# A change to a kernel

A Trainium2 kernel in raw Bass for eight cores. Each change is traced through the code before it is run; then its result is given, and at the end why.

## The inputs

From the reference program:

~~~python
D_MODEL = 1024
BATCH = 1
SEQ = 512
DEPTH = 1
FOX_HEADS = 16
FOX_HEAD_DIM = 64
FOX_WIDTH = FOX_HEADS * FOX_HEAD_DIM
Q_BLOCK = 128
FORGET_BIAS_CENTER = 3.0
GLA_HEADS = 4
GLA_KEY_DIM = D_MODEL // 2
GLA_VAL_DIM = D_MODEL
GLA_HK = GLA_KEY_DIM // GLA_HEADS
GLA_HV = GLA_VAL_DIM // GLA_HEADS
GLA_GATE_RANK = 16
GLA_GATE_NORMALIZER = 16.0
GLA_CHUNK = 64
SPLIT_SIZES = (FOX_WIDTH, FOX_WIDTH, FOX_WIDTH, FOX_HEADS,
               GLA_KEY_DIM, GLA_KEY_DIM, GLA_VAL_DIM, GLA_GATE_RANK, GLA_VAL_DIM,
               D_MODEL, D_MODEL)
IN_COLS = int(sum(SPLIT_SIZES))
SPLIT_POINTS = tuple(int(p) for p in np.cumsum(SPLIT_SIZES)[:-1])
PEER_HEADS = 8
PEER_NKEYS = 128
PEER_N_EXPERTS = PEER_NKEYS * PEER_NKEYS
PEER_QDIM = 256
PEER_HALF = PEER_QDIM // 2
PEER_TOPK = 16
PEER_TOKEN_CHUNK = 128
ALPHA = (2.0 * DEPTH) ** 0.25
BETA = (8.0 * DEPTH) ** -0.25
LN_EPS = 1e-5
RMS_EPS = 1e-6
kernel_name = 'fox_gla_peer_deepnorm_hybrid'
def setup_inputs(seed: int = 0) -> dict:
    key = jax.random.key(seed)
    ks = jax.random.split(key, 20)
    D = D_MODEL
    def nrm(k, shape, scale):
        return jax.random.normal(k, shape, jnp.float32) * scale
    x = nrm(ks[0], (BATCH, SEQ, D), 1.0)
    col_scale = (1.0, 1.0, BETA, 1.0, 1.0, 1.0, BETA, 1.0, 1.0, 1.0, 1.0)
    col_vec = jnp.concatenate([jnp.full((n,), s, jnp.float32) for n, s in zip(SPLIT_SIZES, col_scale)])
    w_in = nrm(ks[1], (DEPTH, D, IN_COLS), D ** -0.5) * col_vec
    b_fgate = FORGET_BIAS_CENTER + nrm(ks[2], (DEPTH, FOX_HEADS), 0.5)
    w_gla_g2 = nrm(ks[3], (DEPTH, GLA_GATE_RANK, GLA_KEY_DIM), GLA_GATE_RANK ** -0.5)
    b_gla_g2 = nrm(ks[4], (DEPTH, GLA_KEY_DIM), 0.1)
    gla_norm_g = 1.0 + nrm(ks[5], (DEPTH, GLA_HV), 0.05)
    w_br_fox = nrm(ks[6], (DEPTH, FOX_WIDTH, D), FOX_WIDTH ** -0.5 * BETA)
    w_br_gla = nrm(ks[7], (DEPTH, GLA_VAL_DIM, D), GLA_VAL_DIM ** -0.5 * BETA)
    w_o = nrm(ks[8], (DEPTH, D, D), D ** -0.5 * BETA)
    ln1_g = 1.0 + nrm(ks[9], (DEPTH, D), 0.05)
    ln1_b = nrm(ks[10], (DEPTH, D), 0.02)
    peer_wq = nrm(ks[11], (DEPTH, D, PEER_HEADS * PEER_QDIM), D ** -0.5)
    peer_subkeys = nrm(ks[12], (DEPTH, PEER_HEADS, 2, PEER_NKEYS, PEER_HALF), PEER_HALF ** -0.5)
    peer_u = nrm(ks[13], (DEPTH, PEER_N_EXPERTS, D), D ** -0.5)
    peer_v = nrm(ks[14], (DEPTH, PEER_N_EXPERTS, D), BETA)
    ln2_g = 1.0 + nrm(ks[15], (DEPTH, D), 0.05)
    ln2_b = nrm(ks[16], (DEPTH, D), 0.02)
    return {'x': x, 'w_in': w_in, 'b_fgate': b_fgate, 'w_gla_g2': w_gla_g2, 'b_gla_g2': b_gla_g2,
            'gla_norm_g': gla_norm_g, 'w_br_fox': w_br_fox, 'w_br_gla': w_br_gla, 'w_o': w_o,
            'ln1_g': ln1_g, 'ln1_b': ln1_b, 'peer_wq': peer_wq, 'peer_subkeys': peer_subkeys,
            'peer_u': peer_u, 'peer_v': peer_v, 'ln2_g': ln2_g, 'ln2_b': ln2_b}
def setup_inputs(seed=0):
    import zlib
    import numpy as np
    out = dict(_drawn_inputs(seed))
    spreads = {}
    factors = {'b_gla_g2': 3.095, 'gla_norm_g': 2.897, 'ln2_b': 2.86}
    for name, (base, spread) in spreads.items():
        noise = np.random.default_rng([zlib.crc32(name.encode()), seed]).standard_normal(out[name].shape)
        drawn = base * np.exp(spread * noise) if base else spread * noise
        out[name] = __import__('jax').numpy.asarray(drawn.astype(out[name].dtype))
    for name, factor in factors.items():
        out[name] = (out[name] * factor).astype(out[name].dtype)
    return out
~~~

## The kernel

This version passes the check below. Parts that the changes do not touch are left out, as marked.

~~~python
from contextlib import ExitStack
import concourse.bass as bass
from concourse import mybir
F32 = mybir.dt.float32
F32R = mybir.dt.float32r
BF16 = mybir.dt.bfloat16
U32 = mybir.dt.uint32
ALU = mybir.AluOpType
ACT = mybir.ActivationFunctionType
AX_X = mybir.AxisListType.X
CORES = 8
P = 128
D = 1024
T = 512
OWN = T // CORES
PAST = T - OWN
TB = T // P
KD = D // P
HALF = 512
COLS = 256
PIECE = KD // 2 * COLS
FOX_HEADS, FOX_DIM = 16, 64
PAIRS = FOX_HEADS // 2
GLA_HEADS, GLA_DK, GLA_DV = 4, 128, 256
SUB = 32
SUBS = OWN // SUB
GATE_NORM = 16.0
RANK = 16
PEER_HEADS, NKEYS, TOPK = 8, 128, 16
HEAD_GROUPS = PEER_HEADS // 2
PICKS = HEAD_GROUPS * TOPK
ALPHA = 2.0 ** 0.25
LN_EPS = 1e-5
RMS_EPS = 1e-6
MASKED = -1e30
LARGEST = 3.0e38
DECAY_CAP = 1e17
KB = 1024
ORDER = [(chunk[:-1], int(chunk[-1])) for chunk in """
    gk0 gk1 gq1 gq0 fk0 fq1 fq0 fq2 fq3 fv0 gog0 gog1 gog2 gog3 fk1 gv0 gv1 gv2 gv3 fv1 zg0 zg1 fk2 zg2 zg3 bg3 bg2
    fv2 bg0 bg1 zf0 zf1 zf2 zf3 fk3 fv3 bf0 bf1 bf2 bf3 wo0 wo1 wo2 wo3 wq0 wq1 wq2 wq3 wq4 wq5 wq6 wq7""".split()]
BY_KEY, BY_ROW, WHOLE = ("gk", "fk"), ("fv",), "wq"
AT = {chunk: n for n, chunk in enumerate(ORDER)}
BY_HALVES = ("bf", "wo")
def fox_head(i, e):
    return 2 * (i - i % 2) + i % 2 + 2 * e
def pieces():
    order = []
    for name, i in ORDER:
        if name not in BY_HALVES:
            order += [(name, i, 0), (name, i, 1)]
        elif i == 0:
            order += [(name, chunk, half) for half in range(2) for chunk in range(D // COLS)]
    return order
PIECE_ORDER = pieces()
PIECES = len(PIECE_ORDER)
BEHIND = {
# ... lines 58 to 66 left out
GLA_TURN_BEFORE = 4
EXTRAS = [[(step[:-1], int(step[-1])) for step in BEHIND.get(name + str(i), "").split()] for name, i in ORDER]
def unit_of(name, i, blk=0):
    return (name, 2 * i + blk) if name in BY_KEY + BY_ROW else (name, i if name in ("wo", "wq") else i // 2)
def units():
    begun, first, last = {}, {}, {}
    for n, (name, i, half) in enumerate(PIECE_ORDER):
        for blk in range(2):
            unit = unit_of(name, i, blk)
            begun.setdefault(unit, len(begun))
            first.setdefault(unit, n)
            last[unit] = n
    return begun, first, last
UNIT, FIRST_PIECE, LAST_PIECE = units()
DONE_ORDER = sorted(UNIT, key=lambda unit: (LAST_PIECE[unit], unit[1]))
FOLD_KINDS = ("gog", "zf", "zg", "gv")
GATE_KINDS = ("bf", "bg")
ENDING = [[unit for unit in DONE_ORDER if LAST_PIECE[unit] // 2 == n] for n in range(len(ORDER))]
RING = 4
GV_END = 2 * AT["gv", 3] + 2
def behind_step(step):
    return 2 * next(n for n, steps in enumerate(EXTRAS) if (step, 0) in steps) + 2
KEY_VALUE = [n for n, (name, _, _) in enumerate(PIECE_ORDER) if name in BY_KEY + BY_ROW]
PART_OF = {n: j for j, n in enumerate(KEY_VALUE)}
KV_END = KEY_VALUE[-1] + 1
KV_NEAR_END = KEY_VALUE[-3] + 1
SPLIT = 4
AHEAD = 3
EARLIER = {("fv", 2): 1}
SPLIT_AT = [[n for n in KEY_VALUE[2:] if max(n // 2 - AHEAD - EARLIER.get(ORDER[n // 2], 0), 0) == chunk]
            for chunk in range(len(ORDER))]
ZF_END, BG_END, SCORED = (2 * max(AT[unit] for unit in AT if unit[0] == name) + 2 for name in ("zf", "bg", "fk"))
WQ_FROM, WQ_LATE = 2 * AT["wq", 0], 2 * AT["wq", 2]
ONCE = {16: 0, 20: 1, 24: 2, 28: 3, 112: 4, 116: 5, 120: 6, 124: 7, 68: 10, 72: 11, 76: 12, 200: 13, 64: 8}
ROWS_END, GATE_END, TURN_END, DIFF_END = 4, 8, 13, 14
LAST_ONES = (184, 188, 192, 200, 168, 172, 160, 164, 176, 180, 40, 44)
SLOTS = [(kb, 0, "once") for kb in ONCE]
# ... lines 104 to 113 left out
SLOT_KB = [kb for kb, _, _ in SLOTS]
def places():
    free = [since for _, since, _ in SLOTS]
    held = [None] * len(SLOTS)
    place, before = [], []
    for n in range(PIECES):
# ... lines 120 to 122 left out
            def order(s):
                kb, _, what = SLOTS[s]
                kept = kb in LAST_ONES
                barred = what == "once" or (kb <= 12 and n >= WQ_FROM) or (kept and 2 * AT["bf", 0] <= n < WQ_LATE)
                return barred, n >= WQ_LATE and not kept, free[s], s
            s = min(range(len(SLOTS)), key=order)
        place.append(s)
        before.append(held[s])
        held[s] = n
        free[s] = n + 1 - (2 * AHEAD if n in PART_OF and n > 2 * AHEAD else 0)
    return place, before
PLACE, BEFORE = places()
GATHERS = [(group, k) for group in range(HEAD_GROUPS) for k in range(TOPK)]
TILES, TILES_KB, TILE_KB = 14, 64, 8
PICKED_AT = {(0, 0): 1, (0, 1): 2, (0, 8): 3, (1, 0): 4, (2, 0): 5, (3, 0): 6}
BATCHES = [(group, first, first + 4) for group in range(HEAD_GROUPS) for first in range(0, TOPK, 4)]
APART = len(GATHERS) - 4
MOST = 4
ROUTED_FIRST = 2
ROUTE_BEFORE = {1: 2, 3: 3}
START_WARMING, WARMING = 3, 3
X1_BANK = (7, 5)
class Steps:
    def __init__(self, eng, sem):
        self.eng, self.sem, self.total = eng, sem, 0
    def did(self, instruction):
        instruction.then_inc(self.sem, 1)
        self.total += 1
        return self.total
    def then(self, instruction):
        self.did(instruction)
        self.eng.wait_ge(self.sem, self.total)
def decoder_layer(nc, xT, x_rows, x_own, key_bias, w_pieces, w_small, b_fgate, w_g2, b_g2, gla_g, ln1_cols, subkeys,
                  uv_tab, ln2_g, ln2_b, out):
    c8 = nc.dram_tensor("c8_scratch", (FOX_HEADS, T), F32).ap()
    uv_rows = uv_tab.rearrange("e (h d) -> (e h) d", h=2)
    with ExitStack() as ctx:
        ctx.enter_context(nc.allow_non_contiguous_dma(reason="small parameter loads"))
        def sem(name):
            return ctx.enter_context(nc.semaphore(name))
        origin = (nc.sbuf_base + 31) // 32 * 32
        def at(name, shape, dt, kb):
            size = 2 if dt == BF16 else 4
            for n in shape[1:]:
                size *= n
            start = origin + int(kb * KB)
            assert start + size <= 229344, (name, start + size)
            return nc.alloc_sbuf_tensor_at(name, shape, dt, offset=start)
        XRAW = at("xT_raw", [P, KD, T], F32, 0)
        FK = at("fox_kT", [P, PAIRS, T], F32, 0)
        RRAW = at("x_rows_raw", [P, TB, D], F32, 16)
        FV = at("fox_v", [P, TB, D], F32, 16)
        XH = at("xT_hi", [P, KD, T], F32R, 32)
        XL = at("xT_lo", [P, KD, T], F32R, 48)
        RH = at("x_rows_hi", [P, TB, D], F32R, 64)
        RL = at("x_rows_lo", [P, TB, D], F32R, 80)
        pr = [at(f"probs{b}", [P, T], F32, 64 + 2 * b) for b in range(2)]
        PT = [at(f"probsT{b}", [P, TB, P], F32, 68 + 2 * b) for b in range(2)]
        FS = at("foxT", [P, PAIRS, OWN], F32, 72)
        ZF = at("fox_gate", [P, D], F32, 76)
        ZG = at("gla_gate", [P, D], F32, 80)
        OG = at("out_gate", [OWN, D], F32, 84)
        GO = at("gla_rows", [OWN, D], F32, 88)
        BR = at("fox_rows_gated", [P, D], F32, 92)
        GK = at("gla_kT", [P, GLA_HEADS, T], F32, 96)
        BS = at("decay_sum", [P, GLA_HEADS, T], F32, 104)
        MG = at("gla_rows_gated", [P, D], F32, 96)
        WR = at("w_o_odd_rows", [OWN, D], F32, 100)
        gn_row = at("gla_norm_rows", [OWN, GLA_DV], F32, 92)
        squares = at("gla_squares", [OWN, D], F32, 104)
        GS = at("glaT", [P, KD, OWN], F32, 108)
# ... lines 194 to 196 left out
        AXS = at("gla_tokens", [P, GLA_HEADS, KD, OWN], F32, 112)
# ... lines 198 to 200 left out
        XS = at("x_ownT", [P, KD, OWN], F32, 184)
        BQ = at("fox_qT", [P, PAIRS, OWN], F32, 188)
        QR = at("q_rows", [P, D], F32, 192)
        GQR = at("gla_q_rows", [P, HALF], F32, 192)
# ... lines 205 to 212 left out
        ATH = at("gla_scores_hi", [P, TB, COLS], F32R, 96)
        ATL = at("gla_scores_lo", [P, TB, COLS], F32R, 100)
        cb = [at(f"c_rows{b}", [P, T], F32, 196 + 2 * b) for b in range(2)]
        ones = at("ones", [P, T], F32, 196)
        QT = at("q_tilde", [P, GLA_HEADS, OWN], F32, 200)
        QI = at("q_inter", [P, GLA_HEADS, OWN], F32, 201)
        KO = at("k_own", [P, SUBS, GLA_HEADS, OWN], F32, 202)
        fold_tmp = [at(f"fold_lo{b}", [OWN, HALF], F32, 200 + 2 * b) for b in range(2)]
        F4 = at("fold_by_4", [P, P], F32, 206.5)
        ident = at("ident", [P, P], F32, 204)
        FF = at("fold", [P, P], F32, 204.5)
# ... lines 224 to 239 left out
        ln_cols = at("ln_gain_bias_cols", [P, 2, KD], F32, 206.21875)
        MS = at("mergedT", [P, KD, OWN], F32, 32)
        XN = at("x_own_rows", [OWN, D], F32, 36)
        H1 = at("h1", [OWN, D], F32, 48)
        X1 = at("x1_rows", [P, D], F32, 52)
        X1T = at("x1T", [P, KD, OWN], F32, 56)
# ... lines 246 to 248 left out
        XA = at("x1_scaled", [P, HALF], F32, 36)
        Y = at("y", [P, HALF], F32, 38)
        stats2 = at("ln2_stats", [P, 2, 6], F32, 56)
        sk = at("subkeysT", [P, 2 * PEER_HEADS, NKEYS], F32, 24)
        PQ = [at(f"peer_q_rows{b}", [P, HALF], F32, 8 + 2 * b) for b in range(2)]
# ... lines 254 to 276 left out
        tiles = [at(f"gathered{s}", [P, 2 * D], F32, TILES_KB + TILE_KB * s) for s in range(TILES)]
        PS = [ctx.enter_context(nc.psum_tensor(f"bank{b}", [P, HALF], F32)) for b in range(8)]
        names = """
            consts_made x_first piece_first hi_first lo_first params_loaded kbias_loaded rows_loaded xh_made xl_made rh_made rl_made xs_made act_step
            dve_step misc_full misc_copied misc_folded pre_full gg_made ff_ln_made ff_min_made c8_made
            c8_stored g_abs_made g_ln_made g_min_made decay_made hi_made lo_made piece_used past_decay own_diff
            own_exp copied past_keys own_ready gq_full gq_read at_full at0_made ath_made atl_made ax_full ax_made
            fq_full bq_made s_full sneg_made exp_done p_normed t_full pt_made pv_full fox_made
            fv_made fold_lo fold_done sq_made ssq_var ssq_std gla_normed gates_ready gla_gated gt_full gs_made
            m_made mt_full ms_made wo_added h1_made z_made late_loaded x1r_full var_made std_made
            x1_made x1t_full sk_loaded qt_full qt_made sc_full sc_read best_made gate_exp idx_made gate_made gelu_made
            sel_made u_used v_used half_stats stats_shared xa_made gn_loaded ln2_loaded ln2_full ln2_made var2_made
            std2_made y_made y_stored x1t_act x1t_dve""".split()
        S = {name: sem(name) for name in names}
        x_loaded = [sem(f"x_loaded{part}") for part in range(4)]
        raw_loaded = [sem(f"raw_loaded{s}") for s in range(len(SLOTS) - len(ONCE) - 4)]
        raw_loaded += x_loaded + raw_loaded[0:len(ONCE)]
        loads_before = [0] * (len(SLOTS) - len(ONCE) - 4) + [1] * (4 + len(ONCE))
        cb_loaded = [sem(f"cb_loaded{b}") for b in range(2)]
        tile_loaded = [sem(f"tile_loaded{s}") for s in range(TILES)]
        v_loaded = [sem(f"v_loaded{s}") for s in range(len(GATHERS) - APART)]
        FOLD = {unit: n for n, unit in enumerate(u for u in DONE_ORDER if u[0] in FOLD_KINDS)}
        COPIED = {unit: n for n, unit in enumerate(u for u in DONE_ORDER if u[0] not in FOLD_KINDS + GATE_KINDS + BY_ROW)}
        GATED = {unit: n for n, unit in enumerate(u for u in DONE_ORDER if u[0] in GATE_KINDS)}
        def loaded(eng, n):
            earlier = [m for m in range(n) if PLACE[m] == PLACE[n]]
            eng.wait_ge(raw_loaded[PLACE[n]], 16 * (loads_before[PLACE[n]] + len(earlier) + 1))
        def gathered(eng, n):
            eng.wait_ge(tile_loaded[n % TILES], 16 * (n // TILES + 1))
        def gathered_v(eng, n):
            if n >= APART:
                eng.wait_ge(v_loaded[n - APART], 16)
            else:
                gathered(eng, n)
        def wait_unit(eng, unit):
            eng.wait_ge(S["piece_used"], LAST_PIECE[unit] + 1)
            return PS[UNIT[unit] % RING]
        def wait_read(eng, unit):
            name, i = unit
            if name in FOLD_KINDS:
                eng.wait_ge(S["fold_done"], FOLD[unit] + 1)
            elif name in GATE_KINDS:
                eng.wait_ge(S["m_made"], GATED[unit] + 1)
            elif name in BY_ROW:
                eng.wait_ge(S["fv_made"], i + 1)
            else:
                eng.wait_ge(S["copied"], COPIED[unit] + 1)
        block = ctx.enter_context(nc.Block())
        @block.sync
        def _(sp):
            def after(n):
# ... lines 328 to 330 left out
                if n == 2 * AT["wq", 1] + 1:
# ... lines 332 to 334 left out
                    for dst, src in ((XN[:, :], x_own), (ln_cols[:, :, :], ln1_cols)):
                        sp.dma_start(dst, src).then_inc(S["late_loaded"], 16)
                if n == PIECES - 1:
                    sp.wait_ge(S["piece_used"], max(m for m in range(PIECES) if SLOT_KB[PLACE[m]] in (0, 4)) + 1)
                    for j, src in enumerate((ln2_g, ln2_b)):
                        sp.dma_start(ln2_rows[:, j, :], src).then_inc(S["ln2_loaded"], 16)
            def load_x(part):
                k = slice(2 * part, 2 * part + 2)
                sp.dma_start(XRAW[:, k, :], xT.rearrange("(k p) t -> p k t", p=P)[:, k, :]).then_inc(x_loaded[part], 16)
            def load_first(half):
                c = slice(half * HALF, (half + 1) * HALF)
                sp.dma_start(XRAW[:, half, :], xT[half * P:(half + 1) * P, :]
                             ).then_inc(x_loaded[0] if half else S["x_first"], 16)
                sp.dma_start(raw[PLACE[0]][:, c], w_pieces[0, :, c]
                             ).then_inc(raw_loaded[PLACE[0]] if half else S["piece_first"], 16)
            for half in range(2):
                load_first(half)
            for n in range(1, PIECES):
# ... lines 353 to 363 left out
                if before in PART_OF:
                    sp.wait_ge(S["lo_made"], PART_OF[before] + 1)
                elif before is not None:
                    sp.wait_ge(S["piece_used"], before + 1)
                elif SLOTS[PLACE[n]][2] == "decay":
                    sp.wait_ge(S["decay_made"], 2 * GLA_HEADS)
# ... lines 370 to 391 left out
            sp.wait_ge(S["y_made"], 1)
            sp.dma_start(out[:, 0:HALF], Y[0:OWN, :]).then_inc(S["y_stored"], 16)
            sp.wait_ge(S["y_stored"], 32)
        CONSTS = 11 + 1 + 3 + 7 + 2 + 3
        ONES_MADE, ONE_MADE = 1, 2
        @block.gpsimd
        def _(pool):
# ... lines 399 to 405 left out
            made.did(pool.memset(maskT[:, :], 1.0))
            made.did(pool.memset(F4[:, :], 0.0))
            made.did(pool.memset(eps_col[:, :], LN_EPS))
            made.did(pool.memset(BS[:, :, OWN:OWN + 1], 0.0))
            made.then(pool.memset(ff_sum[:, OWN:OWN + 1], 0.0))
            def diagonal(m, base, cols):
                return pool.affine_select(out=m[:, :], in_=m[:, :], compare_op=ALU.not_equal, fill=1.0, base=base,
                                          pattern=[[-1, cols]], channel_multiplier=1)
            made.did(diagonal(ident, 0, P))
            for base in (0, OWN, -OWN):
                made.then(diagonal(FF, base, P))
            for base in range(-96, 97, 2 * RANK):
                made.then(diagonal(F4, base, P))
            for base in (0, OWN):
                made.then(diagonal(fold_bf, base, P))
            made.did(pool.affine_select(out=mask_bf[:, :], in_=mask_bf[:, :], compare_op=ALU.is_ge, fill=MASKED,
                                        base=0, pattern=[[-1, OWN]], channel_multiplier=1))
            made.did(pool.affine_select(out=maskT[0:OWN, :], in_=maskT[0:OWN, :], compare_op=ALU.is_ge, fill=0.0,
                                        base=0, pattern=[[1, OWN]], channel_multiplier=-1))
            made.did(pool.iota(iota[:, :], pattern=[[1, TOPK]], base=0, channel_multiplier=0,
                               allow_small_or_imprecise_dtypes=True))
            assert made.total == CONSTS
            for n, (g, k) in enumerate(GATHERS):
                if n < TILES:
                    start = TILES_KB + TILE_KB * n
                    here = [s for s, kb in enumerate(SLOT_KB) if start <= kb < start + TILE_KB]
                    last = max([m for m in range(PIECES) if PLACE[m] in here] + [KV_END])
                    pool.wait_ge(S["piece_used"], last + 1)
                else:
                    pool.wait_ge(S["v_used"], n - TILES + 1)
                if (g, k) in PICKED_AT:
                    pool.wait_ge(S["idx_made"], PICKED_AT[g, k])
                place = expert[:, g * TOPK + k:g * TOPK + k + 1]
                if n < APART:
                    pool.indirect_dma_start(out=tiles[n % TILES][:, :], out_offset=None, in_=uv_tab,
                                            in_offset=bass.IndirectOffsetOnAxis(ap=place, axis=0)
                                            ).then_inc(tile_loaded[n % TILES], 16)
                else:
                    pool.indirect_dma_start(out=tiles[n % TILES][:, 0:D], out_offset=None, in_=uv_rows,
                                            in_offset=bass.IndirectOffsetOnAxis(ap=row_of[:, 0, n - APART:n - APART + 1], axis=0)
                                            ).then_inc(tile_loaded[n % TILES], 16)
            for n in range(APART, len(GATHERS)):
                pool.indirect_dma_start(out=tiles[n % TILES][:, D:], out_offset=None, in_=uv_rows,
                                        in_offset=bass.IndirectOffsetOnAxis(ap=row_of[:, 1, n - APART:n - APART + 1], axis=0)
                                        ).then_inc(v_loaded[n - APART], 16)
        @block.scalar
        def _(act):
            steps = Steps(act, S["act_step"])
            def round_piece(n):
                loaded(act, n)
                j = PART_OF[n]
                if j >= SPLIT:
                    act.wait_ge(S["piece_used"], KEY_VALUE[j - SPLIT] + 1)
                act.activation(hi[j % SPLIT][:, :], raw[PLACE[n]][:, :], ACT.Copy).then_inc(S["hi_made"], 1)
            act.wait_ge(S["consts_made"], ONE_MADE)
            act.activation(spare[:, :], one_col[:, :], ACT.Copy)
            def round_half(half):
                c = slice(half * HALF, (half + 1) * HALF)
                if half:
                    loaded(act, 0)
                else:
                    act.wait_ge(S["piece_first"], 16)
                act.activation(hi[0][:, c], raw[PLACE[0]][:, c], ACT.Copy).then_inc(S["hi_made" if half else "hi_first"], 1)
# ... lines 469 to 480 left out
            def load_c(u):
                for e in range(2):
                    act.dma_start(cb[u % 2][e * OWN:(e + 1) * OWN, :], c8[fox_head(u, e):fox_head(u, e) + 1, :].to_broadcast([OWN, T])
                                  ).then_inc(cb_loaded[u % 2], 16)
            def evacuate(name, i):
# ... lines 486 to 495 left out
                elif name == "fq":
                    if i == 0:
                        act.wait_ge(S["gq_full"], 1)
                    act.activation(QR[:, i * HALF:(i + 1) * HALF], bank[:, :], ACT.Copy).then_inc(S["copied"], 1)
                elif name == "wo":
                    act.activation(WR[:, i * COLS:(i + 1) * COLS], bank[OWN:P, 0:COLS], ACT.Copy).then_inc(S["copied"], 1)
                elif name == "wq":
                    g, e = i // 2, i % 2
                    if g >= 2:
                        act.wait_ge(S["qt_full"], g - 1)
                    act.activation(PQ[g % 2][:, e * COLS:(e + 1) * COLS], bank[:, 0:COLS], ACT.Copy).then_inc(S["copied"], 1)
                elif name in FOLD_KINDS:
                    f = FOLD[name, i]
# ... lines 509 to 514 left out
            def extra(name, i):
# ... lines 516 to 547 left out
                elif name == "gla_scores":
                    act.wait_ge(S["at0_made"], 1)
                    act.activation(ATH[:, 1, :], PS[4][:, COLS:], ACT.Copy).then_inc(S["ath_made"], 1)
                    act.activation(ATH[:, 2:4, :], PS[5][:, :].rearrange("p (b c) -> p b c", b=2), ACT.Copy
                                   ).then_inc(S["ath_made"], 1)
# ... lines 553 to 594 left out
                elif name == "gates":
                    gate_rows, source, func = ((OG, "gog", ACT.Silu), (ZG, "zg", ACT.Sigmoid), (ZF, "zf", ACT.Sigmoid))[i]
                    act.wait_ge(S["fold_done"], FOLD[source, 1] + 1)
                    if i:
                        steps.then(act.activation(gate_rows[OWN:P, :], gate_rows[0:OWN, :], func))
                    act.activation(gate_rows[0:OWN, :], gate_rows[0:OWN, :], func).then_inc(S["gates_ready"], 1)
                elif name == "gla_turn":
# ... lines 602 to 604 left out
                elif name == "merged_turn":
                    act.wait_ge(S["mt_full"], i + 1)
                    act.activation(MS[:, 4 * i:4 * i + 4, :], PS[4 + i][:, 0:COLS].rearrange("p (k t) -> p k t", t=OWN),
                                   ACT.Copy).then_inc(S["ms_made"], 1)
                elif name == "wo_fold" and i == 0:
                    act.activation(spare[:, :], one_col[:, :], ACT.Sqrt)
                elif name == "x1":
                    act.wait_ge(S["var_made"], 1)
                    act.activation(rstd[0:OWN, :], mv[0:OWN, 1:2], ACT.Sqrt, bias=eps_col[0:OWN, 0:1]).then_inc(S["std_made"], 1)
                    act.wait_ge(S["late_loaded"], 32)
                    act.wait_ge(S["x1t_full"], 1)
                    for k in range(KD // 2):
                        act.activation(X1T[:, k, :], PS[4][:, k * OWN:(k + 1) * OWN], ACT.Identity,
                                       bias=ln_cols[:, 1, k:k + 1], scale=ln_cols[:, 0, k:k + 1]).then_inc(S["x1t_act"], 1)
                elif name == "x1_rows":
                    for half in range(2):
                        act.wait_ge(S["x1r_full"], half + 1)
                        act.activation(X1[:, half * HALF:(half + 1) * HALF], PS[X1_BANK[half]][:, :], ACT.Copy
                                       ).then_inc(S["x1_made"], 1)
                elif name == "peer_scores":
                    act.wait_ge(S["qt_full"], i + 1)
                    if i >= 2:
                        act.wait_ge(S["sc_full"], i - 1)
                    act.activation(qT[i % 2][:, :, :, :],
                                   PS[6 + i % 2][:, 0:COLS].rearrange("p (e a t) -> p e a t", e=2, t=OWN), ACT.Copy
                                   ).then_inc(S["qt_made"], 1)
            def behind(chunk):
                for unit in ENDING[chunk]:
                    evacuate(*unit)
                for e in EXTRAS[chunk]:
                    extra(*e)
# ... lines 636 to 639 left out
            def gate_exp(g):
                act.wait_ge(S["best_made"], g + 1)
                act.activation(gate[:, g, :], gate[:, g, :], ACT.Exp, accum_out=gsum[:, g:g + 1]
                               ).then_inc(S["gate_exp"], 1)
# ... lines 644 to 659 left out
            act.wait_ge(S["y_made"], 1)
            act.dma_start(out[:, HALF:D], Y[OWN:P, :]).then_inc(S["y_stored"], 16)
        @block.tensor
        def _(pe):
            BY_NUMBER = {n: unit for unit, n in UNIT.items()}
            def unit_bank(unit, piece):
                n = UNIT[unit]
                if n >= RING and FIRST_PIECE[unit] == piece:
                    before = BY_NUMBER[n - RING]
                    wait_read(pe, before)
                    if before[0] == "wo":
                        pe.wait_ge(S["wo_added"], before[1] + 1)
                return PS[n % RING]
            def by_key(n, name, i, half):
                s = PART_OF[n] % SPLIT
                for blk in range(2):
                    bank = unit_bank((name, 2 * i + blk), n)
                    for kk in range(4):
                        k, c = 4 * half + kk, slice(kk * COLS + blk * P, kk * COLS + (blk + 1) * P)
                        for part, (w, x) in enumerate(((hi, XH), (hi, XL), (lo, XH))):
                            mm = pe.matmul(bank[:, :], w[s][:, c], x[:, k, :], start=(k == 0 and part == 0),
                                           stop=(k == KD - 1 and part == 2))
                mm.then_inc(S["piece_used"], 1)
            def first_keys(n, name, i, half):
                s = PART_OF[n] % SPLIT
                for kk in range(4):
                    k = 4 * half + kk
                    pe.wait_ge(S["hi_first" if k < 2 else "hi_made"], n + 1)
                    for part, (w, x, made) in enumerate(((hi, XH, "xh_made"), (hi, XL, "xl_made"), (lo, XH, None))):
                        if made:
                            pe.wait_ge(S[made], k + 1)
                        else:
                            pe.wait_ge(S["lo_first" if k < 2 else "lo_made"], n + 1)
# ... lines 693 to 711 left out
            OPERAND = {"gq": XS, "fq": XS, "gog": XS, "zf": XS, "zg": XS, "bf": FS, "bg": GS, "wo": MS}
            def own(n, name, i, half):
                unit = unit_of(name, i)
                place = 0 if name == "wo" else i % 2 * COLS
                bank = unit_bank(unit, n)
                begins = half == 0 and (name != "bf" or FIRST_PIECE[unit] == n)
                for kk in range(4):
                    k, c = 4 * half + kk, slice(kk * COLS, (kk + 1) * COLS)
                    e = k % 2
                    stand = AXS[:, i, k, :] if name == "gv" else OPERAND[name][:, k, :]
                    mm = pe.matmul(bank[e * OWN:(e + 1) * OWN, place:place + COLS], stand, raw[PLACE[n]][:, c],
                                   start=begins and kk < 2, stop=k >= KD - 2, skip_group_check=name == "bf")
                mm.then_inc(S["piece_used"], 1)
            def own_whole(n, name, i, half):
                bank = unit_bank((name, i), n)
                for kk in range(4):
                    k, c = 4 * half + kk, slice(kk * COLS, (kk + 1) * COLS)
                    e = k % 2
                    if i == 0:
                        if k < KD // 2:
                            pe.wait_ge(S["x1t_act"], k + 1)
                        else:
                            pe.wait_ge(S["x1t_dve"], k - KD // 2 + 1)
                    mm = pe.matmul(bank[e * OWN:(e + 1) * OWN, 0:COLS], X1T[:, k, :],
                                   raw[PLACE[n]][:, c], start=k < 2, stop=k >= KD - 2)
                mm.then_inc(S["piece_used"], 1)
            def halves(bank, place, stand, moving, start=True, stop=True, skip_group_check=False):
                for e in range(2):
                    r = slice(e * OWN, (e + 1) * OWN)
                    mm = pe.matmul(bank[r, place:place + moving.shape[-1]], stand[:, r], moving, start=start, stop=stop,
                                   skip_group_check=skip_group_check)
                return mm
            def turn_queries(i, e):
                wait_read(pe, ("wq", 2 * i + e))
                for ea in (2 * e, 2 * e + 1):
                    mm = halves(PS[6 + i % 2], ea * OWN, PQ[i % 2][:, ea * P:(ea + 1) * P], FF[:, 0:OWN])
                return mm
            READY = {"gq": ("xs_made", 1), "gv": ("ax_made", TB), "bf": ("fox_made", PAIRS // 2), "bg": ("gs_made", 1)}
            def extra(name, i):
                if name == "misc":
                    pe.wait_ge(S["params_loaded"], 64)
                    pe.wait_ge(S["xh_made"], KD)
                    for k in range(KD):
                        r = slice(k % 4 * 2 * RANK, (k % 4 + 1) * 2 * RANK)
                        mm = pe.matmul(PS[4][r, :], w_misc[:, k, :], XRAW[:, k, :], start=k < 4, stop=k >= 4)
                    mm.then_inc(S["misc_full"], 1)
# ... lines 758 to 844 left out
                elif name == "gla_turn":
                    pe.wait_ge(S["gla_gated"], 1)
                    pe.wait_ge(S["sneg_made"], GLA_TURN_BEFORE - 1)
                    for k in range(KD):
                        mm = pe.transpose(PS[4][:, k * OWN:(k + 1) * OWN], GO[:, k * P:(k + 1) * P], ident[0:OWN, 0:OWN])
                    mm.then_inc(S["gt_full"], 1)
                elif name == "merged_turn":
                    pe.wait_ge(S["sneg_made"], PAIRS)
                    for rows, unit in ((MG, ("bg", i)), (BR, ("bf", i))):
                        wait_read(pe, unit)
                        for k in range(4):
                            mm = halves(PS[4 + i], k * OWN, rows[:, (4 * i + k) * P:(4 * i + k + 1) * P], FF[:, 0:OWN],
                                        start=rows is MG and k == 0, stop=rows is BR and k == 3, skip_group_check=True)
                    mm.then_inc(S["mt_full"], 1)
                elif name == "x1":
                    for b in range(2):
                        pe.wait_ge(S["m_made"], GATED["bf", b] + 1)
                    for _ in range(WARMING):
                        pe.matmul(PS[6][:, :], FF[:, :], BR[:, 0:HALF], start=True, stop=True)
                    for half in range(2):
                        pe.wait_ge(S["z_made"], half + 1)
                        for kk in range(4):
                            k = 4 * half + kk
                            mm = pe.transpose(PS[4 + half][:, kk * OWN:(kk + 1) * OWN], X1[0:OWN, k * P:(k + 1) * P],
                                              ident[0:OWN, 0:OWN])
                        mm.then_inc(S["x1t_full"], 1)
                elif name == "x1_rows":
                    for half in range(2):
                        for kk in range(4):
                            for e in range(2):
                                mm = pe.matmul(PS[X1_BANK[half]][e * OWN:(e + 1) * OWN, kk * P:(kk + 1) * P],
                                               X1T[:, 4 * half + kk, :], ident[:, :], start=True, stop=True)
                        mm.then_inc(S["x1r_full"], 1)
                elif name == "peer_scores":
                    if i == 1:
                        pe.wait_ge(S["x1_made"], 2)
                    if i >= 2:
                        pe.wait_ge(S["qt_made"], i - 1)
                    if i:
                        turn_queries(i, 0)
                    turn_queries(i, 1).then_inc(S["qt_full"], 1)
                    pe.wait_ge(S["qt_made"], i + 1)
                    pe.wait_ge(S["sk_loaded"], 16)
                    if i >= 2:
                        pe.wait_ge(S["sc_read"], i - 1)
                    else:
                        pe.wait_ge(S["x1t_dve"], KD // 2)
                    for a in range(2):
                        for e in range(2):
                            head = i + e * HEAD_GROUPS
                            mm = pe.matmul(PS[4 + i % 2][e * OWN:(e + 1) * OWN, a * NKEYS:(a + 1) * NKEYS],
                                           qT[i % 2][:, e, a, :], sk[:, 2 * head + a, :], start=True, stop=True)
                    mm.then_inc(S["sc_full"], 1)
            pe.wait_ge(S["consts_made"], ONES_MADE)
            for _ in range(START_WARMING):
                pe.matmul(PS[4][:, :], ones[:, 0:P], ones[:, :], start=True, stop=True)
            for n in range(PIECES):
# ... lines 902 to 904 left out
                elif n >= 2:
                    pe.wait_ge(S["lo_made"], PART_OF[n] + 1)
                if name == "wo" and i == 0:
                    pe.wait_ge(S["ms_made"], half + 1)
                if name == "bf" and i == 0 and half == 1:
                    pe.wait_ge(S["fox_made"], PAIRS)
# ... lines 911 to 950 left out
        def _(dve):
            steps = Steps(dve, S["dve_step"])
            def rest(n):
                j = PART_OF[n]
                dve.wait_ge(S["hi_made"], j + 1)
                dve.tensor_tensor(lo[j % SPLIT][:, :], raw[PLACE[n]][:, :], hi[j % SPLIT][:, :].bitcast(F32), ALU.subtract
                                  ).then_inc(S["lo_made"], 1)
# ... lines 958 to 968 left out
            def add_parts(unit, dst, scale=1.0):
                f = FOLD[unit]
                bank = wait_unit(dve, unit)
                dve.wait_ge(S["fold_lo"], f + 1)
                dve.scalar_tensor_tensor(out=dst, in0=bank[0:OWN, :], scalar=scale, in1=fold_tmp[f % 2][:, :], op0=ALU.mult,
                                         op1=ALU.add).then_inc(S["fold_done"], 1)
                dve.wait_ge(S["fold_done"], f + 1)
            def evacuate(name, i):
# ... lines 977 to 988 left out
                elif name in GATE_KINDS:
                    bank = wait_unit(dve, (name, i))
                    dve.wait_ge(S["gates_ready"], {"bg": 2, "bf": 3}[name])
                    rows, z = {"bg": (MG, ZG), "bf": (BR, ZF)}[name]
                    dve.tensor_tensor(rows[:, c], bank[:, :], z[:, c], ALU.mult).then_inc(S["m_made"], 1)
            def extra(name, i):
                if name == "misc_fold":
# ... lines 996 to 1008 left out
                    dve.scalar_tensor_tensor(out=ff_sum[:, OWN:], in0=ff_sum[:, OWN:], scalar=float(FOX_DIM) ** 0.5,
                                             in1=kbias[:, OWN:], op0=ALU.mult, op1=ALU.add).then_inc(S["c8_made"], 1)
                elif name == "pre":
                    for h in range(GLA_HEADS):
# ... lines 1013 to 1082 left out
                elif name == "exp":
                    b = i % 2
                    dve.wait_ge(S["exp_done"], i + 1)
                    steps.then(dve.reciprocal(rinv[b][:, :], rsum[b][:, :]))
                    dve.tensor_scalar(pr[b][:, :], pr[b][:, :], rinv[b][:, 0:1], None, ALU.mult).then_inc(S["p_normed"], 1)
                elif name == "gla_norm":
                    dve.wait_ge(S["sq_made"], GLA_HEADS)
                    dve.tensor_scalar(ssq[:, :], ssq[:, :], 1.0 / GLA_DV, RMS_EPS, ALU.mult, ALU.add).then_inc(S["ssq_var"], 1)
                    dve.wait_ge(S["ssq_std"], 1)
                    steps.then(dve.reciprocal(ssq[:, :], ssq[:, :]))
                    dve.wait_ge(S["gn_loaded"], 16)
                    for h in range(GLA_HEADS):
                        c = slice(h * GLA_DV, (h + 1) * GLA_DV)
                        dve.scalar_tensor_tensor(out=GO[:, c], in0=GO[:, c], scalar=ssq[:, h:h + 1], in1=gn_row[:, :],
                                                 op0=ALU.mult, op1=ALU.mult).then_inc(S["gla_normed"], 1)
                elif name == "gates" and i == 0:
                    dve.wait_ge(S["gla_normed"], GLA_HEADS)
                    dve.wait_ge(S["gates_ready"], 1)
                    dve.tensor_tensor(GO[:, :], GO[:, :], OG[:, :], ALU.mult).then_inc(S["gla_gated"], 1)
                elif name == "wo_fold":
                    c = slice(i * COLS, (i + 1) * COLS)
                    dve.wait_ge(S["late_loaded"], 32)
                    bank = wait_unit(dve, ("wo", i))
                    dve.scalar_tensor_tensor(out=H1[:, c], in0=XN[:, c], scalar=ALPHA, in1=bank[0:OWN, 0:COLS],
                                             op0=ALU.mult, op1=ALU.add).then_inc(S["wo_added"], 1)
                    dve.wait_ge(S["wo_added"], i + 1)
                    wait_read(dve, ("wo", i))
                    dve.tensor_tensor(H1[:, c], H1[:, c], WR[:, c], ALU.add).then_inc(S["h1_made"], 1)
                    dve.wait_ge(S["h1_made"], i + 1)
                    steps.did(dve.bn_stats(stats[0:OWN, i, :], H1[:, c]))
                elif name == "x1":
                    aggregate(stats, "var_made", OWN)
                    invert("std_made", OWN)
                    for half in range(2):
                        c = slice(half * HALF, (half + 1) * HALF)
                        dve.tensor_scalar(X1[0:OWN, c], H1[:, c], mv[0:OWN, 0:1], rstd[0:OWN, 0:1], ALU.subtract, ALU.mult
                                          ).then_inc(S["z_made"], 1)
                    dve.wait_ge(S["x1t_full"], 2)
                    for k in range(KD // 2, KD):
                        kk = k - KD // 2
                        dve.tensor_scalar(X1T[:, k, :], PS[5][:, kk * OWN:(kk + 1) * OWN], ln_cols[:, 0, k:k + 1],
                                          ln_cols[:, 1, k:k + 1], ALU.mult, ALU.add).then_inc(S["x1t_dve"], 1)
                elif name == "peer_scores" and i < ROUTED_FIRST:
                    route(i)
            def aggregate(parts, var_sem, rows=P):
                dve.wait_ge(S["dve_step"], steps.total)
                dve.bn_aggr(mv[0:rows, :], parts[0:rows, :, :].rearrange("p a s -> p (a s)")).then_inc(S[var_sem], 1)
            def invert(std_sem, rows=P):
                dve.wait_ge(S[std_sem], 1)
                steps.then(dve.reciprocal(rstd[0:rows, :], rstd[0:rows, :]))
            def route(g):
                sc = [PS[4 + g % 2][:, a * NKEYS:(a + 1) * NKEYS] for a in range(2)]
                c = cand[:, :, :].rearrange("p a b -> p (a b)")
                bv = best[:, g, :]
                def done(step):
                    dve.wait_ge(S["dve_step"], step)
                def decode(first, last, wide):
                    k, keys = slice(first, last), slice(0, wide)
                    shape = [P, last - first, wide]
                    done(steps.total)
                    dve.tensor_scalar(pos_ab[:, 0, k], pos[:, k], wide.bit_length() - 1, None, ALU.logical_shift_right)
                    steps.then(dve.tensor_scalar(pos_ab[:, 1, k], pos[:, k], wide - 1, None, ALU.bitwise_and))
                    steps.then(dve.tensor_copy(pos_f[:, :, k], pos_ab[:, :, k]))
# ... lines 1146 to 1168 left out
                def pair(wide):
                    shape = [P, wide, wide]
                    return steps.did(dve.tensor_tensor(
                        cand[:, 0:wide, 0:wide] if wide == TOPK else cand8[:, :, :],
                        top_v[:, 0, 0:wide].unsqueeze(2).to_broadcast(shape),
                        top_v[:, 1, 0:wide].unsqueeze(1).to_broadcast(shape), ALU.add))
# ... lines 1175 to 1179 left out
                if g == 0:
# ... lines 1181 to 1188 left out
                    dve.scalar_tensor_tensor(out=expert[:, 0:1], in0=top_f[:, 0, 0:1], scalar=float(NKEYS),
                                             in1=top_f[:, 1, 0:1], op0=ALU.mult, op1=ALU.add).then_inc(S["idx_made"], 1)
                    done(found8)
                    steps.did(dve.max_index(pos[:, 0:8], bv[:, 0:8], c8))
# ... lines 1193 to 1216 left out
                decode(8 if g == 0 else 0, TOPK, TOPK)
                dve.tensor_scalar(gate[:, g, :], bv, bv[:, 0:1], None, ALU.subtract).then_inc(S["best_made"], 1)
            def behind(chunk):
                name, i = ORDER[chunk]
                if (name, i) == ("fv", 0):
                    dve.wait_ge(S["rl_made"], TB)
                for unit in ENDING[chunk]:
                    evacuate(*unit)
                for e in EXTRAS[chunk]:
                    extra(*e)
# ... lines 1227 to 1230 left out
            def normalise(g):
                dve.wait_ge(S["gate_exp"], g + 1)
                steps.then(dve.reciprocal(gsum[:, g:g + 1], gsum[:, g:g + 1]))
                dve.tensor_scalar(gate[:, g, :], gate[:, g, :], gsum[:, g:g + 1], None, ALU.mult).then_inc(S["gate_made"], 1)
            def weigh(b):
                g, first, end = BATCHES[b]
# ... lines 1237 to 1247 left out
                if b >= 2:
                    before = BATCHES[b - 2]
                    dve.wait_ge(S["v_used"], before[0] * TOPK + before[2])
                shape = [P, end - first, OWN]
                dve.tensor_tensor(sel[b % 2][:, 0:end - first, :], coef[:, g, first:end].unsqueeze(2).to_broadcast(shape),
# ... lines 1253 to 1257 left out
            for half in range(2):
                r, c = slice(half * OWN, (half + 1) * OWN), slice(half * HALF, (half + 1) * HALF)
                dve.tensor_scalar(XA[r, :], X1[r, c], ALPHA, None, ALU.mult).then_inc(S["xa_made"], 1)
            for b in range(len(BATCHES)):
                if b in ROUTE_BEFORE:
# ... lines 1263 to 1276 left out
            dve.scalar_tensor_tensor(out=Y[:, :], in0=Y[:, :], scalar=rstd[:, :], in1=lb2[:, :], op0=ALU.mult,
                                     op1=ALU.add).then_inc(S["y_made"], 1)
def kernel(**inputs):
    import numpy as np
    import concourse.bacc as bacc
    from concourse.bass_utils import run_bass_kernel_spmd as run
    def arr(name):
        return np.asarray(inputs[name])[0]
# ... lines 1285 to 1320 left out
    args = [nc.dram_tensor(f"in_{name}", a.shape, mybir.dt.from_np(a.dtype), kind="ExternalInput").ap()
            for name, a in per_core[0].items()]
    out = nc.dram_tensor("out_0", (OWN, D), F32, kind="ExternalOutput").ap()
# ... lines 1324 to 1327 left out
~~~

## The check

Each version is built for the chip and then run in the instruction-level simulator with its race detector on. The run must end, and the outputs must be finite and agree with the reference within bounds. A version can fail by a data race, a semaphore race, a deadlock, NaN or inf, wrong values, a read of memory that it has not written, or a refusal by the build. The simulator fills memory that was never written with NaN and refuses most reads of bytes that still belong to an earlier tile. The race detector takes semaphore waits and drains, with what follows from them, as order. Queue order serves between TensorE's matmuls and transposes, except in the row-tile case below; on another engine it does not order a compute instruction's write after an earlier compute instruction's read, whatever the distance. It also counts as data races, when nothing orders them, two engines on one PSUM bank and 32-partition quadrant, reads included; two matmuls from different row tiles of one tiling mode into one bank and quadrant; and two Pool instructions in which different Q7 cores both read or both write the same 16 partitions, the cores being counted from each operand's start partition. A wait on an engine's compute instruction covers its earlier compute instructions. Most reads of SBUF or PSUM bytes last written under another tensor's name are refused, padding included.

## Change 1, to the kernel above

~~~diff
--- before.py
+++ after.py
@@ -142,6 +142,7 @@
 ROUTE_BEFORE = {1: 2, 3: 3}
 START_WARMING, WARMING = 3, 3
 X1_BANK = (7, 5)
+TURNED_BY_ACT = 5
 class Steps:
     def __init__(self, eng, sem):
         self.eng, self.sem, self.total = eng, sem, 0
@@ -283,7 +284,7 @@
             own_exp copied past_keys own_ready gq_full gq_read at_full at0_made ath_made atl_made ax_full ax_made
             fq_full bq_made s_full sneg_made exp_done p_normed t_full pt_made pv_full fox_made
             fv_made fold_lo fold_done sq_made ssq_var ssq_std gla_normed gates_ready gla_gated gt_full gs_made
-            m_made mt_full ms_made wo_added h1_made z_made late_loaded x1r_full var_made std_made
+            m_made mt_full ms_made odd_added h1_made z_made late_loaded x1r_full var_made std_made
             x1_made x1t_full sk_loaded qt_full qt_made sc_full sc_read best_made gate_exp idx_made gate_made gelu_made
             sel_made u_used v_used half_stats stats_shared xa_made gn_loaded ln2_loaded ln2_full ln2_made var2_made
             std2_made y_made y_stored x1t_act x1t_dve""".split()
@@ -425,6 +426,12 @@
             made.did(pool.iota(iota[:, :], pattern=[[1, TOPK]], base=0, channel_multiplier=0,
                                allow_small_or_imprecise_dtypes=True))
             assert made.total == CONSTS
+            for i in range(D // COLS):
+                c = slice(i * COLS, (i + 1) * COLS)
+                pool.wait_ge(S["late_loaded"], 32)
+                wait_read(pool, ("wo", i))
+                pool.scalar_tensor_tensor(out=WR[:, c], in0=XN[:, c], scalar=ALPHA, in1=WR[:, c], op0=ALU.mult, op1=ALU.add
+                                          ).then_inc(S["odd_added"], 1)
             for n, (g, k) in enumerate(GATHERS):
                 if n < TILES:
                     start = TILES_KB + TILE_KB * n
@@ -612,9 +619,9 @@
                     act.wait_ge(S["var_made"], 1)
                     act.activation(rstd[0:OWN, :], mv[0:OWN, 1:2], ACT.Sqrt, bias=eps_col[0:OWN, 0:1]).then_inc(S["std_made"], 1)
                     act.wait_ge(S["late_loaded"], 32)
-                    act.wait_ge(S["x1t_full"], 1)
-                    for k in range(KD // 2):
-                        act.activation(X1T[:, k, :], PS[4][:, k * OWN:(k + 1) * OWN], ACT.Identity,
+                    for k in range(TURNED_BY_ACT):
+                        act.wait_ge(S["x1t_full"], k // 2 + 1)
+                        act.activation(X1T[:, k, :], PS[4 + k // 4][:, k % 4 * OWN:(k % 4 + 1) * OWN], ACT.Identity,
                                        bias=ln_cols[:, 1, k:k + 1], scale=ln_cols[:, 0, k:k + 1]).then_inc(S["x1t_act"], 1)
                 elif name == "x1_rows":
                     for half in range(2):
@@ -668,7 +675,7 @@
                     before = BY_NUMBER[n - RING]
                     wait_read(pe, before)
                     if before[0] == "wo":
-                        pe.wait_ge(S["wo_added"], before[1] + 1)
+                        pe.wait_ge(S["h1_made"], before[1] + 1)
                 return PS[n % RING]
             def by_key(n, name, i, half):
                 s = PART_OF[n] % SPLIT
@@ -728,10 +735,10 @@
                     k, c = 4 * half + kk, slice(kk * COLS, (kk + 1) * COLS)
                     e = k % 2
                     if i == 0:
-                        if k < KD // 2:
+                        if k < TURNED_BY_ACT:
                             pe.wait_ge(S["x1t_act"], k + 1)
                         else:
-                            pe.wait_ge(S["x1t_dve"], k - KD // 2 + 1)
+                            pe.wait_ge(S["x1t_dve"], k - TURNED_BY_ACT + 1)
                     mm = pe.matmul(bank[e * OWN:(e + 1) * OWN, 0:COLS], X1T[:, k, :],
                                    raw[PLACE[n]][:, c], start=k < 2, stop=k >= KD - 2)
                 mm.then_inc(S["piece_used"], 1)
@@ -861,13 +868,13 @@
                         pe.wait_ge(S["m_made"], GATED["bf", b] + 1)
                     for _ in range(WARMING):
                         pe.matmul(PS[6][:, :], FF[:, :], BR[:, 0:HALF], start=True, stop=True)
-                    for half in range(2):
-                        pe.wait_ge(S["z_made"], half + 1)
-                        for kk in range(4):
-                            k = 4 * half + kk
-                            mm = pe.transpose(PS[4 + half][:, kk * OWN:(kk + 1) * OWN], X1[0:OWN, k * P:(k + 1) * P],
-                                              ident[0:OWN, 0:OWN])
-                        mm.then_inc(S["x1t_full"], 1)
+                    for k in range(KD):
+                        if k % 2 == 0:
+                            pe.wait_ge(S["z_made"], k // 2 + 1)
+                        mm = pe.transpose(PS[4 + k // 4][:, k % 4 * OWN:(k % 4 + 1) * OWN], X1[0:OWN, k * P:(k + 1) * P],
+                                          ident[0:OWN, 0:OWN])
+                        if k % 2:
+                            mm.then_inc(S["x1t_full"], 1)
                 elif name == "x1_rows":
                     for half in range(2):
                         for kk in range(4):
@@ -888,7 +895,8 @@
                     if i >= 2:
                         pe.wait_ge(S["sc_read"], i - 1)
                     else:
-                        pe.wait_ge(S["x1t_dve"], KD // 2)
+                        pe.wait_ge(S["x1t_act"], TURNED_BY_ACT)
+                        pe.wait_ge(S["x1t_dve"], KD - TURNED_BY_ACT)
                     for a in range(2):
                         for e in range(2):
                             head = i + e * HEAD_GROUPS
@@ -1101,25 +1109,21 @@
                     dve.tensor_tensor(GO[:, :], GO[:, :], OG[:, :], ALU.mult).then_inc(S["gla_gated"], 1)
                 elif name == "wo_fold":
                     c = slice(i * COLS, (i + 1) * COLS)
-                    dve.wait_ge(S["late_loaded"], 32)
                     bank = wait_unit(dve, ("wo", i))
-                    dve.scalar_tensor_tensor(out=H1[:, c], in0=XN[:, c], scalar=ALPHA, in1=bank[0:OWN, 0:COLS],
-                                             op0=ALU.mult, op1=ALU.add).then_inc(S["wo_added"], 1)
-                    dve.wait_ge(S["wo_added"], i + 1)
-                    wait_read(dve, ("wo", i))
-                    dve.tensor_tensor(H1[:, c], H1[:, c], WR[:, c], ALU.add).then_inc(S["h1_made"], 1)
+                    dve.wait_ge(S["odd_added"], i + 1)
+                    dve.tensor_tensor(H1[:, c], bank[0:OWN, 0:COLS], WR[:, c], ALU.add).then_inc(S["h1_made"], 1)
                     dve.wait_ge(S["h1_made"], i + 1)
                     steps.did(dve.bn_stats(stats[0:OWN, i, :], H1[:, c]))
                 elif name == "x1":
                     aggregate(stats, "var_made", OWN)
                     invert("std_made", OWN)
-                    for half in range(2):
-                        c = slice(half * HALF, (half + 1) * HALF)
+                    for quarter in range(4):
+                        c = slice(quarter * COLS, (quarter + 1) * COLS)
                         dve.tensor_scalar(X1[0:OWN, c], H1[:, c], mv[0:OWN, 0:1], rstd[0:OWN, 0:1], ALU.subtract, ALU.mult
                                           ).then_inc(S["z_made"], 1)
-                    dve.wait_ge(S["x1t_full"], 2)
-                    for k in range(KD // 2, KD):
+                    for k in range(TURNED_BY_ACT, KD):
                         kk = k - KD // 2
+                        dve.wait_ge(S["x1t_full"], k // 2 + 1)
                         dve.tensor_scalar(X1T[:, k, :], PS[5][:, kk * OWN:(kk + 1) * OWN], ln_cols[:, 0, k:k + 1],
                                           ln_cols[:, 1, k:k + 1], ALU.mult, ALU.add).then_inc(S["x1t_dve"], 1)
                 elif name == "peer_scores" and i < ROUTED_FIRST:
~~~

### Trace

**Step 1. The hunks, in order.**
- A new constant `TURNED_BY_ACT = 5`.
- The semaphore name `wo_added` becomes `odd_added`.
- Pool gains four `scalar_tensor_tensor` into `WR` from `XN` and `WR`, each incrementing `odd_added`.
- ACT `x1`: five columns `X1T[:, 0..4]` instead of four, from `PS[4]` and `PS[5]`, each with its own wait on `x1t_full`.
- PE `unit_bank`: waits on `h1_made` after a `wo` unit.
- PE `own_whole`: the split between `x1t_act` and `x1t_dve` moves from 4 to 5.
- PE `x1`: eight transposes, a `z_made` wait before each pair, an `x1t_full` increment after each pair.
- PE `peer_scores`, i < 2: waits for both `x1t_act` 5 and `x1t_dve` 3.
- DVE `wo_fold`: one add of the bank and `WR`. DVE `x1`: `X1` in quarters, then k = 5, 6, 7 from `PS[5]`.

**Step 2. The semaphore rename.** Printed users of `wo_added` were `unit_bank` and `wo_fold`, and both are changed. Whether an omitted line (in `after`, for example) still names it cannot be seen, so nothing is concluded from that.

**Step 3. Pool operands.** `WR` is `[OWN, D]` F32 at 100 KB and `XN` is `[OWN, D]` F32 at 36 KB, both in SBUF and both starting at partition 0. The Trainium skill's PSUM page bars GpSimd from PSUM; no operand here is in PSUM. Columns are 0:256, 256:512, 512:768, 768:1024. Every operand starts at partition 0, so core k touches its own 16 partitions throughout. The Trainium skill does not say whether this particular opcode is accepted on Pool; a small doubt stays.

**Step 4. Who writes the Pool inputs first?** `XN` comes by a DMA that increments `late_loaded` by 16; with `ln_cols` the total is 32, and `late_loaded >= 32` closes it. `WR[:, c]` is written by ACT's `act.activation(WR[:, i * COLS:...], bank[OWN:P, 0:COLS], ...).then_inc(S["copied"], 1)`, and `wait_read(pool, ("wo", i))` waits on that count. The in-place write is elementwise over the same columns.

**Step 5. Can the gathers overwrite `WR` early?** Tile 4 spans 96 to 104 KB and holds `WR`. Its gather follows the Pool wait `idx_made >= 1`, from gather 0. DVE makes that increment in `route(0)`, after all `wo_fold` adds. A wait on an engine's compute instruction covers its earlier compute instructions, so DVE's reads of `WR`, and through `odd_added` the Pool writes, come before. `XA` and `Y` lie over `XN`; DVE writes them after its `odd_added >= 4` wait, so Pool's reads of `XN` are done.

**Step 6. Does Pool block anything?** Pool waits for `late_loaded` and `copied`, neither of which needs a gather in the printed lines. Its gathers start later, and DVE needs only `odd_added`. No cycle is visible.

**Step 7. `wo_fold` and the bank release.** DVE waits `piece_used` through `wait_unit`, then `odd_added >= i+1`. It reads `bank[0:OWN]`, quadrants 0 and 1, while ACT reads `bank[OWN:P]`, quadrants 2 and 3, so they do not collide. ACT's read is also already finished by way of `copied`. The sole DVE bank read increments `h1_made`, which PE awaits with `before[1] + 1`, while `wait_read(pe, before)` covers ACT. `bn_stats` follows the `h1_made` wait. The removed DVE wait on `late_loaded` guarded `XN` and, later, `ln_cols`; the chain Pool `late_loaded` → `odd_added` → DVE still covers `ln_cols`.

**Step 8. Counts on `x1t_act` and `x1t_dve`.** ACT makes 5 and DVE makes 3. In `own_whole`, k = 0 awaits `x1t_act` 1, k = 4 awaits 5, k = 5 awaits `x1t_dve` 1, and k = 7 awaits 3. All are reachable. In `peer_scores`, 5 and 3 match, covering both banks before PE writes scores.

**Step 9. Data of the transposes.** The k = 0, 1 pair reads `X1` columns 0:256, which is quarter 0, after `z_made >= 1`. The k = 6, 7 pair reads 768:1024 after `z_made >= 4`. `x1t_full` becomes 1, 2, 3, 4 after k = 1, 3, 5, 7. Readers wait `k // 2 + 1`: k = 0 and 1 for 1, k = 4 and 5 for 3, k = 7 for 4. Bytes are right: k = 4 is `PS[5]` columns 0:64 and k = 5 is columns 64:128.

**Step 10. Are the banks exclusive while ACT reads bank 4?** PE writes k = 0, 1 into `PS[4]` columns 0:128 and raises `x1t_full` to 1. ACT's k = 0 read of `PS[4]` columns 0:64 on all 128 partitions may then go, once `std_made`'s preceding work and `late_loaded` are met. PE goes on to k = 2, whose only new condition is `z_made >= 2`, and writes `PS[4]` columns 128:192 on the same quadrants. `z_made` 2 comes from DVE, which waits on nothing that ACT does after k = 0: `invert` needs only `std_made`. PE has no wait on `x1t_act` in this branch. So ACT's reads of k = 0, 1 and PE's writes of k = 2, 3 are unordered in one bank and four quadrants. Disjoint columns do not help: the Trainium skill's PSUM page states that a different address in the same bank and quadrant still collides. In the version before, `x1t_full` rose to 1 only after k = 3, so bank 4 was complete.

**Step 11. Bank 5.** `x1t_full >= 3` releases both ACT's k = 4 read and DVE's k = 5 read of `PS[5]`, on all partitions. Nothing orders the two, and reads against reads count. PE's k = 6, 7 writes await only `z_made >= 4`, so they are also unordered against ACT's k = 4 and DVE's k = 5 reads. DVE's k = 6 waits for `x1t_full >= 4`, which orders it after PE, yet ACT's k = 4 read can still be running beside it.

**Step 12. Weighing.** Steps 3 to 9 found no other printed fault. The unordered pairs of steps 10 and 11 hold on every schedule, as missing order rather than chance of timing. The forecast is that the race detector stops first at the `x1` stage, on `PS[4]` between PE's k = 2 transpose and ACT's first `X1T` activation, with bank 5 as further instances.

Verdict before the run: it fails with a data race (chance of passing: 4 in 100).

### Result

The version was refused by the build.

~~~text
ValueError: I-519: Engine Pool is invalid for TensorScalarPtr instruction. Must be DVE. A scalar_tensor_tensor runs only on the Vector engine (DVE), and the compiler refuses the program. Use nc.vector.scalar_tensor_tensor
  line 1328, in kernel: decoder_layer(nc, *args, out)
  line 398, in decoder_layer: @block.gpsimd
  line 433, in _: pool.scalar_tensor_tensor(out=WR[:, c], in0=XN[:, c], scalar=ALPHA, in1=WR[:, c], op0=ALU.mult, op1=ALU.add
~~~

## Trying a fix

The build stops at line 433, the added `pool.scalar_tensor_tensor` into `WR`: the message says that its TensorScalarPtr instruction may run only on DVE, not on Pool. Step 3 left this as a small doubt. The repair must keep the residual sum off DVE. ACT already copies the odd half into `WR`, so it can scale `XN` by `ALPHA` before its first `wo` copy; `copied` then covers the scaling, and Pool needs only a `tensor_tensor` add. Steps 10 and 11 name faults still behind the refusal. Bank 4 must be complete before ACT reads it (`x1t_full` 2), and bank 5 before DVE does (4). ACT's k = 4 needs another bank: bank 6 is already free there, as the warming matmuls write it just before.

~~~diff
--- before.py
+++ after.py
@@ -144,4 +144,5 @@
 X1_BANK = (7, 5)
 TURNED_BY_ACT = 5
+TURN_BANK = (4, 4, 4, 4, 6, 5, 5, 5)
 class Steps:
     def __init__(self, eng, sem):
@@ -431,6 +432,5 @@
                 pool.wait_ge(S["late_loaded"], 32)
                 wait_read(pool, ("wo", i))
-                pool.scalar_tensor_tensor(out=WR[:, c], in0=XN[:, c], scalar=ALPHA, in1=WR[:, c], op0=ALU.mult, op1=ALU.add
-                                          ).then_inc(S["odd_added"], 1)
+                pool.tensor_tensor(WR[:, c], XN[:, c], WR[:, c], ALU.add).then_inc(S["odd_added"], 1)
             for n, (g, k) in enumerate(GATHERS):
                 if n < TILES:
@@ -506,4 +506,7 @@
                     act.activation(QR[:, i * HALF:(i + 1) * HALF], bank[:, :], ACT.Copy).then_inc(S["copied"], 1)
                 elif name == "wo":
+                    if i == 0:
+                        act.wait_ge(S["late_loaded"], 32)
+                        act.activation(XN[:, :], XN[:, :], ACT.Copy, scale=ALPHA)
                     act.activation(WR[:, i * COLS:(i + 1) * COLS], bank[OWN:P, 0:COLS], ACT.Copy).then_inc(S["copied"], 1)
                 elif name == "wq":
@@ -621,6 +624,6 @@
                     act.wait_ge(S["late_loaded"], 32)
                     for k in range(TURNED_BY_ACT):
-                        act.wait_ge(S["x1t_full"], k // 2 + 1)
-                        act.activation(X1T[:, k, :], PS[4 + k // 4][:, k % 4 * OWN:(k % 4 + 1) * OWN], ACT.Identity,
+                        act.wait_ge(S["x1t_full"], max(k // 2 + 1, 2))
+                        act.activation(X1T[:, k, :], PS[TURN_BANK[k]][:, k % 4 * OWN:(k % 4 + 1) * OWN], ACT.Identity,
                                        bias=ln_cols[:, 1, k:k + 1], scale=ln_cols[:, 0, k:k + 1]).then_inc(S["x1t_act"], 1)
                 elif name == "x1_rows":
@@ -872,5 +875,5 @@
                         if k % 2 == 0:
                             pe.wait_ge(S["z_made"], k // 2 + 1)
-                        mm = pe.transpose(PS[4 + k // 4][:, k % 4 * OWN:(k % 4 + 1) * OWN], X1[0:OWN, k * P:(k + 1) * P],
+                        mm = pe.transpose(PS[TURN_BANK[k]][:, k % 4 * OWN:(k % 4 + 1) * OWN], X1[0:OWN, k * P:(k + 1) * P],
                                           ident[0:OWN, 0:OWN])
                         if k % 2:
@@ -1124,5 +1127,5 @@
                     for k in range(TURNED_BY_ACT, KD):
                         kk = k - KD // 2
-                        dve.wait_ge(S["x1t_full"], k // 2 + 1)
+                        dve.wait_ge(S["x1t_full"], 4)
                         dve.tensor_scalar(X1T[:, k, :], PS[5][:, kk * OWN:(kk + 1) * OWN], ln_cols[:, 0, k:k + 1],
                                           ln_cols[:, 1, k:k + 1], ALU.mult, ALU.add).then_inc(S["x1t_dve"], 1)
~~~

Pool keeps only an SBUF add. ACT reads bank 4 after its four transposes and bank 6 after k = 4; DVE alone reads bank 5 after k = 7. PE awaits all five `x1t_act` counts before bank 6 is used again. The main new risk is ACT's earlier wait on `late_loaded`: the guards of that load are left out, and one needing later ACT work would deadlock. Left-out readers of `XN` or uses of `wo_added` are a smaller risk. Chance of passing: 80 in 100.

The patched version passed the check.

The run confirms that the build accepts Pool's `tensor_tensor` and that the patched version passes; it was not run on a chip. No run tested the `XN` scaling or the bank hunks alone. The patch cures the fault. It gives up scaling on Pool and the early reads of a half-finished bank. "keep the residual sum off DVE" is too broad: DVE still adds the bank to `WR`. A separate scaling instruction on Pool is another place. That ACT's k = 4 "needs another bank" is too strong as well: in bank 5, ACT could wait for `x1t_full` 4 and DVE for `x1t_act` 5, which would also keep the engines apart; this is untried.

## Why change 1 failed

The rule that decides is the build's own, and it comes from the message: the fused form belongs to one engine, whatever the operands and waits. Before the change, DVE issued it in `wo_fold`, and Pool computed nothing on `XN` or `WR`.

The faults of steps 10 and 11 have another rule, on the Trainium skill's PSUM page: two engines must be kept apart by bank and quadrant, reads included. Raising `x1t_full` once per finished bank, with one reading engine for each, had protected these lines.

On a chip. The build refuses this version, so no program exists and nothing reaches a chip.

The trace in hindsight. Step 3 left the deciding question open: it checked memory, shapes and partitions, kept "a small doubt" about the opcode on Pool, and step 12 dropped that doubt from the ranking. In the printed kernel, every `scalar_tensor_tensor` is issued as `dve.`, while the printed Pool compute is memset, `affine_select` and iota. That hinted at the limit without proving it, and a build refusal precedes any race.

Steps 10 and 11 named a second fault, which follows from the printed waits, but no run showed that race. The patched version lacks it: ACT reads bank 4 once its four transposes are done, k = 4 has bank 6 to itself, and DVE alone reads bank 5 after k = 7. Step 12's forecast that the race detector stops first was false, and so was the verdict's kind of failure: the build refused the program before any race could be checked.

To carry over. When a change moves an instruction to another engine, check that the exact fused opcode is allowed there before tracing order; `scalar_tensor_tensor` is refused on Pool, while a plain `tensor_tensor` add built there in this case.
